# A change to a kernel

A Trainium2 kernel in raw Bass. Each change is traced through the code before it is run; then its result is given, and at the end why.

## The inputs

From the reference program:

~~~python
D_MODEL = 1024
BATCH = 1
SEQ = 256
DEPTH = 4
DEC_BATCH = 8
DEC_SEQ = 16
PAST_LEN = 128
CHUNK = 64
N_META = 16
N_MIXERS = 3
N_A = (DEPTH + N_MIXERS - 1) // N_MIXERS
N_B = (DEPTH + N_MIXERS - 2) // N_MIXERS
N_C = DEPTH // N_MIXERS
N_HEADS = 16
N_KV_HEADS = 4
HEAD_DIM = D_MODEL // N_HEADS
GROUP = N_HEADS // N_KV_HEADS
IDX_HEADS = 8
IDX_DIM = 64
TOP_K_MAX = 256
Q_BLOCK = 128
NEG_INF = -1e30
N_BUCKETS = 32
MAX_DISTANCE = 128
D_RNN = D_MODEL
LRU_BLOCKS = 4
LRU_BLOCK = D_RNN // LRU_BLOCKS
CONV_B = 4
LRU_C = 8.0
CONV_C = 3
D_FF = -(-8 * D_MODEL // (3 * 256)) * 256
RMS_EPS = 1e-6
kernel_name = "hybrid_dsa_rglru_shortconv_stream_step"
~~~

The reference program's inputs, by name, type and shape:

~~~text
x_prompt: float32 [1, 256, 1024]
x_sample: float32 [8, 16, 1024]
cache_k: float32 [2, 8, 128, 4, 64]
cache_v: float32 [2, 8, 128, 4, 64]
cache_kidx: float32 [2, 8, 128, 64]
state_h: float32 [1, 8, 1024]
state_conv_b: float32 [1, 8, 3, 1024]
state_conv_c: float32 [1, 8, 2, 1024]
meta_tokens: float32 [16, 1024]
rel_bias: float32 [32, 16]
norm_mix: float32 [4, 1024]
norm_ffn: float32 [4, 1024]
norm_final: float32 [1024]
a_wq: float32 [2, 1024, 1024]
a_wk: float32 [2, 1024, 256]
a_wv: float32 [2, 1024, 256]
a_wo: float32 [2, 1024, 1024]
a_wiq: float32 [2, 1024, 512]
a_wik: float32 [2, 1024, 64]
a_wiw: float32 [2, 1024, 8]
b_wy: float32 [1, 1024, 1024]
b_by: float32 [1, 1024]
b_wx: float32 [1, 1024, 1024]
b_bx: float32 [1, 1024]
b_conv_w: float32 [1, 4, 1024]
b_conv_b: float32 [1, 1024]
b_wr: float32 [1, 4, 256, 256]
b_br: float32 [1, 1024]
b_wi: float32 [1, 4, 256, 256]
b_bi: float32 [1, 1024]
b_lam: float32 [1, 1024]
b_wo: float32 [1, 1024, 1024]
b_bo: float32 [1, 1024]
c_win: float32 [1, 1024, 3072]
c_conv_w: float32 [1, 3, 1024]
c_wo: float32 [1, 1024, 1024]
f_wg: float32 [4, 1024, 2816]
f_wu: float32 [4, 1024, 2816]
f_wd: float32 [4, 2816, 1024]
~~~

## The kernel

This version passes the check below. Parts that the changes do not touch are left out, as marked.

~~~python
from contextlib import ExitStack
import numpy as np
import concourse.bass as bass
from concourse import mybir
F32 = mybir.dt.float32
F32R = mybir.dt.float32r
BF16 = mybir.dt.bfloat16
ALU = mybir.AluOpType
ACT = mybir.ActivationFunctionType
D = 1024
CH = D // 128
META, SEQ = 16, 256
NP_TOK = META + SEQ
NB, NQ, PAST = 8, 16, 128
# ... lines 15 to 33 left out
RING = 4
# ... lines 35 to 44 left out
def rec_unit(kind, m):
    k = REC.index((kind, m))
    return k, sum(1 for kd, _ in REC[:k] if kd != "g")
# ... lines 48 to 54 left out
def bucket_runs():
    ends = BUCKET_FROM[1:] + [REL + 1]
    runs = []
    for b, (lo, hi) in enumerate(zip(BUCKET_FROM, ends)):
# ... lines 59 to 68 left out
def core_groups(a):
    groups = []
    for gp in range(2):
        for t, r0 in ((0, 0), (0, 2), (1, 0), (1, 2)) if gp == 0 else ((0, 0), (1, 0), (0, 2), (1, 2)):
            groups.append([("prompt", gp, (t, gi, r)) for r in (r0, r0 + 1) for gi in range(2)])
        for half in range(2):
            groups.append([("sample", gp, 4 * half + b) for b in range(4)])
        if a == 0:
            groups.append([("meta", gp, 0)])
    return groups
GROUPS = [core_groups(a) for a in range(2)]
ITEMS = [[it for g in GROUPS[a] for it in g] for a in range(2)]
N_IT = [len(i) for i in ITEMS]
IB = [0, N_IT[0]]
GROUP_OF = [[g for g, its in enumerate(GROUPS[a]) for _ in its] for a in range(2)]
LAST = [[max(n for n, h in enumerate(GROUP_OF[a]) if h == g) for g in range(len(GROUPS[a]))] for a in range(2)]
GB = [0, len(GROUPS[0])]
PROMPT = [[n for n, it in enumerate(ITEMS[a]) if it[0] == "prompt"] for a in range(2)]
PB = [0, len(PROMPT[0])]
def buffer_of(a, g):
    return (g - len(GROUPS[a]) // 2 * GROUPS[a][g][0][1]) % 2
def turn_uses(a):
    at, k = [], 0
    for its in GROUPS[a]:
        kind, _, what = its[0]
        for s in range(len(its)):
            if kind == "meta" or (kind == "prompt" and what[0]):
# ... lines 96 to 103 left out
def slot_of(a, n):
    g = GROUP_OF[a][n]
    return n - (LAST[a][g] - len(GROUPS[a][g]) + 1)
def fours(a, g):
    return sum(len(its) == 4 for its in GROUPS[a][:g])
def fourth(a, k):
    return [g for g, its in enumerate(GROUPS[a]) if len(its) == 4][k]
FB = [0, fours(0, len(GROUPS[0]))]
SLOT_COL = (0, 256, 128, 384)
def samples(a, g):
    return sum(its[0][0] == 'sample' for its in GROUPS[a][:g])
SB = [0, samples(0, len(GROUPS[0]))]
def out_groups(a):
    og, k = [], 0
    for gp in range(2):
        for its in GROUPS[a]:
# ... lines 120 to 122 left out
            if kind == "prompt":
# ... lines 124 to 131 left out
LAG_NORM, LAG_TURN, LAG_COPY, LAG_PV, LAG_HI, LAG_LO = 1, 3, 4, 5, 6, 7
WO_TAIL = 9
Q_LATE = 8
def dense_steps(a):
    half = N_IT[a] // 2
    steps = [[] for _ in range(N_IT[a] + LAG_PV + 1)]
    for b in range(32):
        steps[b * (half + Q_LATE) // 32].append((b // 8, b % 8))
    first, last = half + Q_LATE, N_IT[a] + LAG_PV - 1
    for b in range(32):
        n = first + b * (last - first + 1) // (32 - WO_TAIL) if b < 32 - WO_TAIL else last + 1
        steps[n].append((4 + b // 8, b % 8))
    return steps
DENSE = [dense_steps(a) for a in range(2)]
OPENING = (11, 18, 20, 22)
def step_of(a, k, b):
    return next(n for n, blocks in enumerate(DENSE[a]) if (k, b) in blocks)
def program(nc, w_all, x_t, params, consts, rel_t, st_b, st_h, st_c, ck_t, cki_t, cv,
            y_t, k_t, v_t, ki_t, h_o, cb_o, cc_o):
    ctx = ExitStack()
    with ctx:
        cursor = [nc.sbuf_base if not callable(nc.sbuf_base) else nc.sbuf_base()]
        cursor[0] = (cursor[0] + 63) // 64 * 64
        def at(name, shape, dt, offset):
            return nc.alloc_sbuf_tensor_at(name, shape, dt, offset=offset)
# ... lines 157 to 171 left out
        def sem(name):
            return ctx.enter_context(nc.semaphore(name))
# ... lines 174 to 180 left out
        w_hi, w_lo = sb("w_hi", [128, RING, 1024], F32R), sb("w_lo", [128, RING, 1024], F32R)
# ... lines 182 to 214 left out
        R = Region(rh, hbytes)
# ... lines 216 to 226 left out
        few_t = at("few_t", [128, 512], F32, R.at + 4096)
        assert R.at + 6144 <= R.end
        ki_s = R.sb("ki_s", [128, NB, KEYS_S])
        R = Region(rb, buf_bytes)
# ... lines 231 to 234 left out
        NR = 4
# ... lines 236 to 244 left out
        R = Region(rtemp, 4 * T * 4)
        NL = 5
# ... lines 247 to 252 left out
        R = Region(rh, hbytes)
# ... lines 254 to 262 left out
        R = Region(rh, hbytes)
# ... lines 264 to 268 left out
        bank = [ctx.enter_context(nc.psum_tensor(f"bank{n}", [128, 512], F32)) for n in range(8)]
# ... lines 270 to 282 left out
        silu_ready = sem("silu_ready")
        hid_ready = sem("hid_ready")
        hid_hi = sem("hid_hi")
        in_x = [sem(f"in_x{n}") for n in range(CH // 2)]
        in_par, in_small, in_rel, in_cache = sem("in_par"), sem("in_small"), sem("in_rel"), sem("in_cache")
        in_bias = sem("in_bias")
        zeroed, ZEROED = sem("zeroed"), 6 + NL
        scores_copied = sem("scores_copied")
        half_done = sem("half_done")
        first_done = sem("first_done")
        set_up = sem("set_up")
        consts_made = sem("consts_made")
        pool_set = sem("pool_set")
        rel_out = sem("rel_out")
        step = sem("step")
        y_out = sem("y_out")
        out_sem = sem("out_sem")
        aux_done = sem("aux_done")
        aux_ready = sem("aux_ready")
        sc_done = sem("sc_done")
        relu_done = sem("relu_done")
        summed = sem("summed")
        wsum_done = sem("wsum_done")
        masks = sem("masks")
        vt_done, vt_ready = sem("vt_done"), sem("vt_ready")
        lg_done, lg_ready = sem("lg_done"), sem("lg_ready")
        ex_done, pn_ready, biased_ready = sem("ex_done"), sem("pn_ready"), sem("biased_ready")
        tr_done = sem("tr_done")
        pt_copied = sem("pt_copied")
# ... lines 312 to 318 stand in the diff
        rows_set, tap_ready = sem("rows_set"), sem("tap_ready")
        xc_fed = sem("xc_fed")
        gate_out = sem("gate_out")
        th_ready, decays = sem("th_ready"), sem("decays")
        q_ready, sqrt_ready = sem("q_ready"), sem("sqrt_ready")
        h0_ready, xs_ready = sem("h0_ready"), sem("xs_ready")
        tail, yh_ready, hy_hi = sem("tail"), sem("yh_ready"), sem("hy_hi")
        hist = sem("hist")
        gated = sem("gated")
        gained = sem("gained")
        sq_in, part_sq = sem("sq_in"), sem("part_sq")
        last_sq, front_sq, front_x, diag_ready = sem("last_sq"), sem("front_sq"), sem("front_x"), sem("diag_ready")
        rows_twice, row_copied, y_pool = sem("rows_twice"), sem("row_copied"), sem("y_pool")
        rows_out = sem("rows_out")
        y_ready = sem("y_ready")
        def width(item):
            kind, _, what = item
            return (KEYS_A, KEYS_B)[what[0]] if kind == "prompt" else KEYS_S if kind == "sample" else META
        def turned(item):
            kind, _, what = item
            if kind == "prompt":
                return [META, META + 128] if what[0] else [META]
            return [0]
        def dense_bank(a, k):
            return bank[(TILE0[LAYER_OF_A[a]] + 13 + k % 2) % 4]
        def logit_bank(a, n):
            return bank[(TILE0[LAYER_OF_A[a]] + 15 + n % 2) % 4]
        def few_upto(a, n):
            return 4 * FB[a] + sum(ITEMS[a][i][0] != "meta" for i in range(n + 1))
        def few_turned(a, g):
            kind, gp, what = GROUPS[a][g][0]
            t = pt[gp][buffer_of(a, g)]
            return t[:, 2, 384:512] if kind == "prompt" and what[0] else t[:, 1, 128:256]
        def uses_upto(a, g):
            return UB[a] + USE[a][LAST[a][g]][0] + 1
# ... lines 354 to 378 left out
        def out_views(a, g, dst):
            kind, gp, what = GROUPS[a][g][0]
            ps = bank[6 + OUT[a][g][0] % 2]
            rows = [slice(0, 64), slice(64, 128)]
            h = slice(4 * gp, 4 * gp + 4)
            if kind == "prompt":
                c = META + 128 * what[0]
                return [(ps[:, 0:512].rearrange("p (r q) -> p r q", r=4), dst[:, h, c:c + 128])]
            if kind == "sample":
                c = S0 + NQ * what
                return [(ps[rows[gi], :].rearrange("p (b1 b2 g r q) -> p g r b2 b1 q", b1=2, b2=2, g=2, r=4)[:, gi, :, b2],
                         dst[rows[gi], h, c:c + 64].rearrange("p r (b2 b1 q) -> p r b2 b1 q", b2=2, b1=2)[:, :, b2])
                        for gi in range(2) for b2 in range(2)]
            return [(ps[rows[gi], 64 * gi:64 * gi + 64].rearrange("p (r q) -> p r q", r=4), dst[rows[gi], h, 0:META])
                    for gi in range(2)]
        def backwards(v):
            n = v.shape[-1]
            return bass.AP(v.tensor, offset=v.offset + n - 1, ap=[list(v.ap[0]), [-1, n]])
        block = ctx.enter_context(nc.Block())
        @block.sync
        def _(sp):
            def load(i, u, k):
# ... lines 401 to 403 left out
                src = w_all[u] if i is None else w_all[bass.ds(i * k + u, 1)].rearrange("o p n -> (o p) n")
                sp.dma_start(raw[:, s, :], src).then_inc(raw_in[s], 16)
# ... lines 406 to 412 left out
            for dst, src in ((cst, consts), (stb, st_b), (sth, st_h), (stc, st_c)):
                sp.dma_start(dst[:], src).then_inc(in_small, 16)
# ... lines 415 to 422 left out
            def load_halves(w):
                for n in range(8):
# ... lines 425 to 427 left out
                    src = w_all[m:m + 2, :, c:c + 512].rearrange("o p n -> p o n")
                    sp.dma_start(raw[:, u % RING, :].rearrange("p (o n) -> p o n", o=2), src).then_inc(raw_in[u % RING], 16)
# ... lines 430 to 440 left out
        def _(pool):
            pool.memset(ones[:], 1.0).then_inc(pool_set, 1)
            pool.memset(eps_c[:], EPS).then_inc(pool_set, 1)
            def zeros_of_scores():
                for v in (w_blk, kiz, qi_blk):
                    pool.memset(v[:], 0.0).then_inc(zeroed, 1)
            def zeros_of_core():
                for v in (kz[:], q_blk[:]):
                    pool.memset(v, 0.0).then_inc(zeroed, 1)
            def load_core(a):
                pool.dma_start(bias_p[:], bass.AP(scratch.tensor, offset=RELW - 1 - (REL - META - 128) - (NP_TOK - 1),
                                                  ap=[[1, 128], [RELW, HEADS], [1, NP_TOK]])).then_inc(in_bias, 16)
                for pr in range(2):
                    pool.dma_start(bias_s[:, pr, :], bass.AP(scratch.tensor, offset=8 * pr * RELW + RELW - 1 - (REL - PAST) - (KEYS_S - 1),
                                   ap=[[RELW, 8], [1, NQ], [1, KEYS_S]])).then_inc(in_bias, 16)
                    pool.dma_start(bias_m[:, pr, :], bass.AP(scratch.tensor, offset=8 * pr * RELW + RELW - 1 - REL - (META - 1),
# ... lines 457 to 474 left out
            def histories(rows, first, step_, width, n):
                v = rows[:, :, first - width:first]
                return bass.AP(v.tensor, offset=v.offset, ap=[list(v.ap[0]), list(v.ap[1]), [step_, n], [1, width]])
            def rows_of_core(a):
                pool.wait_ge(in_bias, 96 * (a + 1))
                pool.wait_ge(vt_done, a + 1)
                pool.memset(few_t[:], 0.0).then_inc(zeroed, 1)
                def biased(j):
                    _, gp, (t, gi, r) = ITEMS[a][PROMPT[a][j]]
                    keys = width(ITEMS[a][PROMPT[a][j]])
# ... lines 485 to 489 left out
                def few_keys(n):
                    kind, gp, _ = ITEMS[a][n]
                    if kind == "meta":
                        return
                    f, s = fours(a, GROUP_OF[a][n]), slot_of(a, n)
                    if f >= 2:
                        pool.wait_ge(tr_done, UB[a] + USE[a][LAST[a][fourth(a, f - 2)]][0] + 1)
                    pool.wait_ge(rinv_ready, IB[a] + n + 1)
                    c = 0 if kind == "prompt" else PAST
# ... lines 499 to 559 left out
            for v in lg:
                pool.memset(v[:], 0.0).then_inc(zeroed, 1)
            for l in range(DEPTH):
                if l in LAYER_OF_A:
                    a = LAYER_OF_A.index(l)
                    if a:
# ... lines 566 to 570 left out
                        for v in lg:
                            pool.memset(v[:], 0.0).then_inc(zeroed, 1)
# ... lines 573 to 575 left out
                    for gi in range(2):
                        rows = slice(64 * gi, 64 * gi + 64)
                        pool.dma_start(k_t[a][rows, :, 0:NP_TOK], kz[rows, gi, :, :]).then_inc(out_sem, 16)
# ... lines 579 to 601 left out
        def _(pe):
            def unit(i, u, k, blocks, rhs, c0, ps, first, last, fed_from=None, cols=128, done=True, half=None, after=None):
# ... lines 604 to 610 left out
                for n, (b, kc) in enumerate(blocks):
# ... lines 612 to 615 left out
                    wh, wl = (w[:, s, b * 128:b * 128 + cols] for w in (w_hi, w_lo))
# ... lines 617 to 621 left out
                    elif half is not None and n == len(blocks) - 1:
# ... lines 623 to 658 left out
            def attention(l, a):
# ... lines 660 to 678 left out
                for n, c in enumerate((META, META + 128, S0)):
# ... lines 680 to 691 left out
                def score(k):
# ... lines 693 to 699 left out
                    elif k < 12:
# ... lines 701 to 703 left out
                    elif k % 2 == 0 and k < 28:
# ... lines 705 to 710 left out
                    elif k == 29:
# ... lines 712 to 719 left out
                def values_by_token():
# ... lines 721 to 723 left out
                    for n in range(5):
                        for ch in range(2):
                            col = 256 * (n % 2) + 128 * ch
                            if n < 2:
                                src = v_f[:, ch, META + 128 * n:META + 128 * n + 128]
                            else:
                                src = v_p[:, ch, 4 * (n - 2):4 * (n - 2) + 4, :].rearrange("p b k -> p (b k)")
                            mm = pe.transpose(bank[5 + n // 2][:, col:col + 128], src, ident)
# ... lines 732 to 740 left out
                def dense(k, b):
# ... lines 742 to 755 left out
                    wh, wl = (w[:, u % RING, 128 * b:128 * b + 128] for w in (w_hi, w_lo))
# ... lines 757 to 761 left out
                    elif k >= 4 and b == 3:
                        mm.then_inc(half_done, 1)
                def logits(n):
                    kind, gp, what = ITEMS[a][n]
                    keys = width(ITEMS[a][n])
# ... lines 767 to 771 left out
                    if kind == "prompt":
# ... lines 773 to 775 left out
                    elif kind == "sample":
# ... lines 777 to 785 left out
                def turn(n):
                    k, h, ends = USE[a][n]
                    g, s = GROUP_OF[a][n], slot_of(a, n)
                    if h == 0:
                        if k >= 2:
                            pe.wait_ge(pt_copied, UB[a] + k - 1)
# ... lines 792 to 796 left out
                    for i, c in enumerate(turned(ITEMS[a][n])):
# ... lines 798 to 800 left out
                        pe.wait_ge(few_ready, 4 * FB[a] + 4 * f + 4)
                        mm = pe.transpose(ps[:, 256:384], few[f % 2][:], ident)
                    if ends:
                        mm.then_inc(tr_done, 1)
                def values(g):
                    kind, gp, what = GROUPS[a][g][0]
                    p = pt[gp][buffer_of(a, g)]
                    og, ends = OUT[a][g]
                    pe.wait_ge(pt_copied, uses_upto(a, g))
                    if og >= 2:
                        pe.wait_ge(o_ready, OB[a] + og - 1)
                    ps = bank[6 + og % 2]
                    if kind == "prompt":
                        col = 128 * what[2]
                        for i in range(2 if what[0] else 1):
                            for gi in range(2):
                                v = 64 * (2 * gp + gi)
                                pe.matmul(ps[64 * gi:64 * gi + 64, col:col + 256], v_tok[:, i, v:v + 64],
                                          p[:, i, 256 * gi:256 * gi + 256], start=(i == 0), stop=False)
                        pe.wait_ge(v_meta_ready, a + 1)
                        for s in range(4):
                            gi, c = s % 2, col + 128 * (s // 2)
                            v = 64 * (2 * gp + gi)
                            mm = pe.matmul(ps[64 * gi:64 * gi + 64, c:c + 128], v_meta[:, s, v:v + 64], few_turned(a, g),
                                           start=False, stop=(s >= 2))
                    elif kind == "sample":
                        pe.wait_ge(in_bias, 96 * (a + 1))
                        for n, (_, _, b) in enumerate(GROUPS[a][g]):
                            for gi in range(2):
# ... lines 830 to 836 stand in the diff
                            mm = pe.matmul(half(ps[rows, :]), v_tok[:, 2 + what // 4, v:v + 64], half(few_t[:]), start=False, stop=True)
                    else:
                        mm = pe.matmul(ps[:, 0:128], v_meta[0:META, 0, 128 * gp:128 * gp + 128], p[0:META, 0, 0:128],
                                       start=True, stop=True)
                    mm.then_inc(pv_done, 1)
                for n in range(N_IT[a] + LAG_PV + 1):
                    if n < N_IT[a]:
                        logits(n)
                    for k, b in DENSE[a][n]:
                        dense(k, b)
                    if 0 <= n - LAG_TURN < N_IT[a]:
                        turn(n - LAG_TURN)
                    for g, e in enumerate(LAST[a]):
                        if e + LAG_PV == n:
                            values(g)
                pe.wait_ge(o_ready, OB[a] + N_OUT[a])
                pe.wait_ge(lg_ready, IB[a] + N_IT[a])
                for m in range(8):
                    j, u = 25 + m, u0 + 21 + m // 2
                    pe.wait_ge(evacuated, t0 + (j - 1 if m < 2 else j - 3))
                    unit(None, u, 0, [(4 * (m % 2) + b, 4 + b) for b in range(4)], (b_hi, b_lo), c0, bank[(t0 + j) % 4],
                         True, True, done=(m % 2 == 1), half=(first_done if m % 2 == 0 else None))
            def recurrent(l):
                u0, t0, f = UNIT0[l], TILE0[l], FED[l]
                for k, (kind, m) in enumerate(REC):
                    if kind == "g":
                        pe.wait_ge(xc_fed, 2 * m + 2)
                        if not m:
                            pe.wait_ge(rstd_ready, 2 * l + 1)
# ... lines 866 to 886 left out
                u0, t0, f = UNIT0[l], TILE0[l], FED[l]
                project(l, u0, t0, 6, (a_hi, a_lo), 0, f["in"], 2 * l)
                project(l, u0 + 24, t0 + 24, 2, (b_hi, b_lo), 0, f["v"])
            pe.wait_ge(pool_set, 1)
            for _ in range(WARM_UP):
                pe.matmul(bank[7][:, 0:128], ones[:], ones[:], start=True, stop=True)
            attention(0, 0)
            ffn(0)
            recurrent(1)
            ffn(1)
            conv(2)
            ffn(2)
            attention(3, 1)
            ffn(3)
            tile_of = lambda v, c: v[:, META + 128 * c:META + 128 * c + 128]
            pe.wait_ge(acc_ready, acc_count(8, CH - 1))
            for c in range(3):
                pe.matmul(bank[4][:, 8 * c:8 * c + 8], tile_of(sqsum, c), ones[:, 0:8], start=(c == 0), stop=False)
            for _ in range(TAIL_BUSY):
                pe.matmul(bank[7][:, 0:128], ones[:], ones[:], start=True, stop=True)
            pe.wait_ge(front_sq, 1)
            for c in range(2):
                pe.matmul(bank[4][:, 8 * c:8 * c + 8], tile_of(gate_s, c), ones[:, 0:8], start=False, stop=False)
            pe.wait_ge(last_sq, 1)
            pe.matmul(bank[4][:, 16:24], tile_of(gate_s, 2), ones[:, 0:8], start=False, stop=True).then_inc(ss_done, 1)
            for _ in range(TAIL_BUSY):
                pe.matmul(bank[7][:, 0:128], ones[:], ones[:], start=True, stop=True)
            for c in range(3):
                pe.wait_ge(diag_ready, c + 1)
# ... lines 916 to 926 stand in the diff
            act.dma_start(x[:, 1, :], x_t[:, 1, :]).then_inc(in_second, 16)
            act.dma_start(x[:, 4:6, :], x_t[:, 4:6, :]).then_inc(in_x[2], 16)
            def split(i, k, u):
                if i is None and u >= NU:
                    return
                s = u % RING
                if u >= RING:
                    act.wait_ge(unit_used, aff(i, k, u - RING + 1))
                act.wait_ge(raw_in[s], aff(i, 4 * k, 16 * (u // RING + 1)))
                nc.scalar.activation(w_hi[:, s, :], raw[:, s, :], ACT.Copy).then_inc(hi_ready, 1)
            def normed(n, m, tile, dst, g):
                if tile is not None:
                    act.wait_ge(evacuated, tile + 1)
                nc.scalar.activation(dst[:, m, :], x[:, m, :], ACT.Copy, scale=par[:, g, m:m + 1]).then_inc(xhi, 1)
            tables = [-1]
            def table(func):
                tables[0] += 1
                nc.scalar.activation(warm[:, tables[0]:tables[0] + 1], ones[:, 0:1], func)
            def rms(n):
                if n == 0:
                    act.wait_ge(pool_set, 2)
                act.wait_ge(ss_done, n + 1)
                nc.scalar.activation(std[:], bank[4][:, 0:T], ACT.Sqrt, bias=eps_c[:], scale=1.0 / D).then_inc(std_ready, 1)
            def residual(l, u_end, tile, dst, g):
                table(ACT.Sqrt)
                for m in range(CH):
                    for u in range(u_end[m][0], u_end[m][1]):
                        split(None, 0, u + AHEAD)
                    if dst is not None:
                        normed(None, m, tile + m, dst, g)
                    elif g == P_NFIN:
# ... lines 958 to 961 left out
                        nc.scalar.activation(yg[:, m, :], x[:, m, :], ACT.Copy, scale=par[:, g, m:m + 1]).then_inc(gained, 1)
# ... lines 963 to 970 left out
            def ffn(l):
# ... lines 972 to 975 left out
                with act.Fori(0, FCH // 2) as i:
                    for j in range(2):
# ... lines 978 to 982 left out
                        dst = h_hi[:, bass.ds(i * 2 + j, 1), c0:T].rearrange("p o t -> p (o t)")
                        nc.scalar.activation(dst, hid_s[:, c0:T], ACT.Copy).then_inc(hid_hi, 1)
# ... lines 985 to 987 left out
            def attention(l, a):
# ... lines 989 to 993 left out
                def relu(r):
                    act.wait_ge(sc_done, 20 * a + r + 1)
                    src = bank[6 + r % 2]
# ... lines 997 to 1005 left out
                        keys = KEYS_S
                        dst = relu_s[r - 12][:]
                    nc.scalar.activation(dst, src[:, 0:keys], ACT.Relu).then_inc(relu_done, 1)
                for j, (lo, hi) in zip((5, 6, 7, 8), ((0, 8), (8, 14), (14, 18), (18, 20))):
                    split(None, 0, u0 + j + AHEAD)
                    for r in range(lo, hi):
                        relu(r)
                for j in (9, 10, 11, 12):
                    split(None, 0, u0 + j + AHEAD)
                    if j == 10 and a == 0:
                        act.wait_ge(set_up, 1)
                        nc.scalar.activation(small[:, 2, :], small[:, 1, :], ACT.Exp, scale=-1.0).then_inc(set_up, 1)
                def exp(n):
                    keys = width(ITEMS[a][n])
                    act.wait_ge(lg_ready, IB[a] + n + 1)
                    b8 = n % 8
                    nc.scalar.activation(lg[n % NL][:, 0:keys], lg[n % NL][:, 0:keys], ACT.Exp, bias=nmx[:, b8:b8 + 1],
                                         scale=-1.0, accum_out=esum[:, b8:b8 + 1]).then_inc(ex_done, 1)
                def copies(n):
                    k = USE[a][n][0]
                    kind, gp, what = ITEMS[a][n]
                    g, s = GROUP_OF[a][n], slot_of(a, n)
                    p, ps = pt[gp][buffer_of(a, g)], bank[4 + k % 2]
                    act.wait_ge(tr_done, UB[a] + k + 1)
                    if g >= 2:
                        act.wait_ge(pv_done, GB[a] + g - 1)
                    if gp and buffer_of(a, g):
                        act.wait_ge(unit_used, u0 + 17)
                    tiles = 3 if s == 3 else 2
# ... lines 1035 to 1043 stand in the diff
                    act.wait_ge(vt_ready, a + 1)
                    for s in range(4):
                        ins = nc.scalar.activation(v_meta[:, s, :], bank[6][:, 0:256], ACT.Copy,
                                                   scale=cst[:, C_BSEL + 2 * s:C_BSEL + 2 * s + 1])
                    ins.then_inc(v_meta_ready, 1)
                def high(g):
                    act.wait_ge(pv_done, GB[a] + g + 1)
                    if g < 2:
                        act.wait_ge(out_sem, 16 * OUTS[l])
                    for src, dst in out_views(a, g, b_hi):
                        ins = nc.scalar.activation(dst, src, ACT.Copy)
                    ins.then_inc(o_hi, 1)
                start = [step_of(a, k, 0) for k in range(8)]
                for n in range(N_IT[a] + LAG_HI):
                    if 0 <= n - LAG_COPY < N_IT[a] and USE[a][n - LAG_COPY][2]:
                        copies(n - LAG_COPY)
                    for g, e in enumerate(LAST[a]):
                        if e + LAG_HI == n and OUT[a][g][1]:
                            high(g)
                    if n < N_IT[a]:
                        exp(n)
                    if n == 2:
                        values_of_meta()
                    for k in range(8):
                        if start[k] == n:
                            split(None, 0, u0 + 13 + k + AHEAD)
                residual_pairs(u0 + 21, t0 + 25, a_hi, P_NFFN + l)
            def recurrent(l):
                u0, t0 = UNIT0[l], TILE0[l]
# ... lines 1073 to 1080 left out
                def high(m):
                    act.wait_ge(conv_ready, m + 1)
                    nc.scalar.activation(b_hi[:, m, :], xc[:, m, :], ACT.Copy).then_inc(conv_hi, 1)
                def gate(w):
                    act.wait_ge(unit_used, u0 + rec_unit("g", w)[0] + 1)
                    for half in range(2):
                        m = 2 * w + half
                        for g, dst in enumerate((a_r, ti)):
# ... lines 1089 to 1104 left out
                def merged_high(m):
                    act.wait_ge(yh_ready, m + 1)
                    nc.scalar.activation(b_hi[:, m, :], y_b[:, m, :], ACT.Copy).then_inc(hy_hi, 1)
# ... lines 1108 to 1124 left out
            def conv(l):
                u0, t0 = UNIT0[l], TILE0[l]
                rms(2 * l)
                for m in range(CH):
# ... lines 1129 to 1131 left out
                    nc.scalar.activation(b_hi[:, m, :], hid_s[:], ACT.Copy).then_inc(conv_hi, 1)
# ... lines 1133 to 1139 left out
            nc.scalar.activation(w_hi[:, 0, 0:512], raw[:, 0, 0:512], ACT.Copy).then_inc(first_hi, 1)
            act.wait_ge(in_second, 16)
            normed(None, 1, None, a_hi, P_NMIX)
            nc.scalar.activation(w_hi[:, 0, 512:1024], raw[:, 0, 512:1024], ACT.Copy).then_inc(hi_ready, 1)
# ... lines 1144 to 1162 left out
            nc.scalar.activation(silu_s[:, 0:T - META], bank[6][:, 0:T - META], ACT.Copy).then_inc(row_copied, 1)
# ... lines 1164 to 1169 left out
        def _(dve):
            steps = [0]
            def chain(ins):
                steps[0] += 1
                ins.then_inc(step, 1)
                dve.wait_ge(step, steps[0])
            def split(i, k, u):
# ... lines 1177 to 1180 left out
                nc.vector.tensor_tensor(w_lo[:, s, :], raw[:, s, :], w_hi[:, s, :].bitcast(F32), ALU.subtract).then_inc(lo_ready, 1)
# ... lines 1182 to 1191 left out
            def scaled(dst, ps, c0=0, rows=128, src=None):
                src = ps[0:rows, 0:T - c0] if src is None else src
                return nc.vector.tensor_tensor(dst, src, rstd[0:rows, c0:T], ALU.mult)
# ... lines 1195 to 1225 left out
            def ffn(l):
                u0, t0, c0 = UNIT0[l] + MIX[l], TILE0[l] + MIXT[l], C0[l]
                rms(2 * l + 1)
                with dve.Fori(0, FCH // 2) as i:
                    for j in range(2):
# ... lines 1231 to 1241 left out
                        m = bass.ds(i * 2 + j, 1)
# ... lines 1243 to 1247 left out
            def attention(l, a):
                u0, t0 = UNIT0[l], TILE0[l]
                c0 = C0[l]
                rows = [slice(0, 64), slice(64, 128)]
# ... lines 1252 to 1260 left out
                scaled(kiw[0:72, :], ps, rows=72).then_inc(evacuated, 1)
                def indexer_q(j):
                    ps = tile(1 + j)
                    if j == 0:
                        dve.wait_ge(zeroed, ZEROED * a + 3)
                    nc.vector.tensor_tensor(qi_t[:, j, :], ps[:, 0:SEQ], rstd[:, META:S0], ALU.mult)
                    for par_, p in enumerate(rows):
                        c = 64 * par_ + NQ * j
                        ins = nc.vector.tensor_tensor(qi_blk[p, :, c:c + NQ], streams(ps[p, SEQ:T - META]), streams(rstd[p, S0:T]), ALU.mult)
                    ins.then_inc(evacuated, 1)
# ... lines 1271 to 1273 left out
                for par_, p in enumerate(rows):
                    ins = nc.vector.tensor_copy(kiz[p, par_, :], kiw[0:64, 0:NP_TOK])
                ins.then_inc(aux_ready, 1)
                for par_ in range(2):
                    ins = nc.vector.tensor_tensor(
# ... lines 1279 to 1281 left out
                ins.then_inc(aux_ready, 1)
                nc.vector.tensor_copy(ki_s[0:64, :, PAST:KEYS_S], streams(kiw[0:64, S0:T]))
                nc.vector.tensor_copy(ki_s[64:128, :, PAST:KEYS_S], streams(kiw[0:64, S0:T])).then_inc(step, 1)
                steps[0] += 1
# ... lines 1286 to 1290 left out
                for odd in range(2):
                    ins = nc.vector.tensor_tensor(
# ... lines 1293 to 1295 left out
                ins.then_inc(aux_ready, 1)
# ... lines 1297 to 1299 left out
                def sums(r):
# ... lines 1301 to 1305 left out
                    for n, h in enumerate(heads):
                        src = relu_p[s % NR][:, keys * n:keys * n + keys]
                        if h == 0:
                            ins = nc.vector.tensor_scalar(w, src, w_tok[:, t, 0:1], None, ALU.mult)
                        else:
                            ins = nc.vector.scalar_tensor_tensor(out=w, in0=src, scalar=w_tok[:, t, h:h + 1], in1=w,
                                                                 op0=ALU.mult, op1=ALU.add)
                        if n < len(heads) - 1:
                            chain(ins)
                    ins.then_inc(summed, 1)
# ... lines 1316 to 1322 left out
                def mask_made(t):
                    nc.vector.tensor_scalar(mask[t][:], work[t][:], TAKEN, MASKED, ALU.not_equal, ALU.mult).then_inc(masks, 1)
                def keys_out(k):
                    ps = done(5 + k)
                    if k == 0:
                        dve.wait_ge(zeroed, ZEROED * a + 4)
                    if k < 2:
                        for gi, p in enumerate(rows):
                            nc.vector.tensor_tensor(kz[p, gi, k, :], ps[p, 0:S0], rstd[p, 0:S0], ALU.mult)
                        nc.vector.tensor_tensor(k_s[:, :, k, PAST:KEYS_S], streams(ps[:, S0:T]), streams(rstd[:, S0:T]),
                                                ALU.mult).then_inc(evacuated, 1)
                    else:
                        scaled(v_f[:, k - 2, :], ps).then_inc(evacuated, 1)
                def queries(dst, src, r):
                    return nc.vector.scalar_tensor_tensor(out=dst, in0=src, scalar=HD ** -0.5, in1=r, op0=ALU.mult, op1=ALU.mult)
                def queries_out(m, ps):
                    if m == 0:
                        dve.wait_ge(zeroed, ZEROED * a + 5)
                    gp, r = m // 4, m % 4
                    queries(q_t[:, m, :], ps[:, META - c0:S0 - c0], rstd[:, META:S0])
                    for gi, p in enumerate(rows):
                        c = 64 * gi + NQ * r
                        if not c0:
                            queries(q_blk[p, gp, NB, c:c + NQ], ps[p, 0:META], rstd[p, 0:META])
                        ins = queries(q_blk[p, gp, 0:NB, c:c + NQ], streams(ps[p, S0 - c0:T - c0]), streams(rstd[p, S0:T]))
                    ins.then_inc(evacuated, 1)
                def values_out():
                    dve.wait_ge(vt_done, a + 1)
# ... lines 1351 to 1366 stand in the diff
                    nc.vector.tensor_copy(v_p[:, :, 0:4, 0:META], v_f[:, :, 0:META].rearrange("p c (o q) -> p c o q", o=1)
                                          .to_broadcast([128, 2, 4, META])).then_inc(v_spread, 1)
                split(None, 0, u0 + 5 + AHEAD)
                for r in range(8):
                    sums(r)
                if a == 0:
                    constants()
                admitted(0)
                keys_out(0)
                split(None, 0, u0 + 6 + AHEAD)
                for r in range(8, 12):
                    sums(r)
                admitted(1)
                for _ in range(2):
                    take(0)
                keys_out(1)
                split(None, 0, u0 + 7 + AHEAD)
                for _ in range(4):
                    take(0)
                keys_out(2)
                split(None, 0, u0 + 8 + AHEAD)
                for _ in range(2):
                    take(0)
                mask_made(0)
                keys_out(3)
                spread()
                split(None, 0, u0 + 9 + AHEAD)
                for _ in range(3):
# ... lines 1395 to 1397 left out
                for _ in range(2):
# ... lines 1399 to 1406 left out
                for _ in range(2):
# ... lines 1408 to 1411 left out
                dve.wait_ge(zeroed, ZEROED * a + 5 + NL)
                def reduced(n):
                    kind, gp, what = ITEMS[a][n]
                    keys = width(ITEMS[a][n])
# ... lines 1416 to 1419 left out
                    if kind == "prompt":
# ... lines 1421 to 1423 left out
                        bias = bm[j % 3][:, 0:keys]
                    elif kind == "sample":
                        bias = backwards(bias_s[:, gp, :])
                    else:
                        bias = backwards(bias_m[:, gp, :])
                    nc.vector.tensor_tensor_reduce(lg[n % NL][:, 0:keys], logit_bank(a, n)[:, 0:keys], bias, -1.0, 3.0e38,
                                                   ALU.add, ALU.min, nmx[:, n % 8:n % 8 + 1]).then_inc(lg_ready, 1)
                def normalise(n):
                    kind, gp, what = ITEMS[a][n]
                    dve.wait_ge(ex_done, IB[a] + n + 1)
                    b8 = n % 8
                    nc.vector.reciprocal(rinv[:, b8:b8 + 1], esum[:, b8:b8 + 1]).then_inc(rinv_ready, 1)
                    dve.wait_ge(rinv_ready, IB[a] + n + 1)
                    row = lg[n % NL][:, META:width(ITEMS[a][n])] if kind == "prompt" else lg[n % NL][:, 0:PAST]
                    nc.vector.tensor_scalar(row, row, rinv[:, b8:b8 + 1], None, ALU.mult).then_inc(pn_ready, 1)
                def low(g):
                    dve.wait_ge(o_hi, OB[a] + OUT[a][g][0] + 1)
                    for (src, dst), (_, hi) in zip(out_views(a, g, b_lo), out_views(a, g, b_hi)):
                        ins = nc.vector.tensor_tensor(dst, src, hi.bitcast(F32), ALU.subtract)
                    ins.then_inc(o_ready, 1)
                def half_out(m):
                    if m % 2:
                        dve.wait_ge(unit_used, u0 + 17 + m // 2 + 1)
                    else:
                        dve.wait_ge(half_done, 4 * a + m // 2 + 1)
                    xm = x[:, m, c0:T]
                    nc.vector.tensor_tensor(xm, dense_bank(a, 4 + m)[:, 0:T - c0], xm, ALU.add).then_inc(evacuated, 1)
                start = [step_of(a, k, 0) for k in range(8)]
                ends = [step_of(a, k, 7) for k in range(4)] + [step_of(a, 4 + m // 2, 4 * (m % 2) + 3) for m in range(8)]
# ... lines 1453 to 1461 stand in the diff
                        low(len(LAST[a]) - 1)
                    for k in range(12):
                        if ends[k] + 1 == n:
                            if k < 4:
                                dve.wait_ge(unit_used, u0 + 13 + k + 1)
                                queries_out(4 + k, dense_bank(a, k))
                            else:
                                half_out(k - 4)
                    for g, e in enumerate(LAST[a]):
                        if e + LAG_LO == n < N_IT[a] + LAG_LO - 1 and OUT[a][g][1]:
                            low(g)
                    if n in OPENING:
                        split(None, 0, u0 + 12 + OPENING.index(n) + AHEAD)
                    for k in range(len(OPENING) - 1, 8):
                        if start[k] + 1 == n:
                            split(None, 0, u0 + 13 + k + AHEAD)
                    if n == 2:
                        take(1)
                    if n == 3:
                        mask_made(1)
                    if n in (4, 6, 8, 10, 12):
                        take(2)
                    if n == 13:
                        mask_made(2)
                dve.wait_ge(evacuated, t0 + 25)
                residual_pairs(u0 + 21, lambda m: bank[(t0 + 25 + m) % 4], c0, FIRST0[l], P_NFFN + l)
            def recurrent(l):
                u0, t0 = UNIT0[l], TILE0[l]
                rows = lambda v: v.rearrange("p (b w) -> p b w", b=NB)
                def copy_out(k, kind, m):
# ... lines 1492 to 1497 left out
                    else:
                        nc.vector.tensor_tensor(xe[:, m, 3:XC_P], ps[:, 0:S0], rstd[:, 0:S0], ALU.mult)
                        nc.vector.tensor_tensor(rows(xe[:, m, XC_P:XCW])[:, :, 3:XC_S], rows(ps[:, S0:T]), rows(rstd[:, S0:T]),
                                                ALU.mult).then_inc(evacuated, 1)
                def taps(m):
# ... lines 1503 to 1511 left out
                    nc.vector.scalar_tensor_tensor(out=rows(xc[:, m, S0:T]), in0=rows(xe[:, m, XC_P:XCW])[:, :, 3:XC_S], scalar=cw(3),
                                                   in1=rows(cv[:, XC_P:XCW])[:, :, 0:NQ], op0=ALU.mult, op1=ALU.add).then_inc(conv_ready, 1)
# ... lines 1514 to 1518 left out
                def recur(m0):
                    pair = (m0, m0 + 1)
                    first = lambda m: rows(xc[:, m, S0:T])[:, :, 0]
# ... lines 1522 to 1525 left out
                    for n, m in enumerate(pair):
# ... lines 1527 to 1529 left out
                    for n, m in enumerate(pair):
# ... lines 1531 to 1557 left out
            def conv(l):
# ... lines 1559 to 1561 left out
                rows = lambda v: v.rearrange("p (b w) -> p b w", b=NB)
                for m in range(CH):
                    nc.vector.tensor_copy(rows(ce[:, m, CC_P:CCW])[:, :, 0:2], stc[:, m, :, :])
                for m in range(CH):
# ... lines 1566 to 1573 left out
                    nc.vector.tensor_tensor(rows(ce[:, m, CC_P:CCW])[:, :, 2:CC_S], rows(gate_s[:, S0:T]), rows(up_s[:, S0:T]),
# ... lines 1575 to 1583 left out
                    chain(nc.vector.scalar_tensor_tensor(out=rows(cc2[:, S0:T]), in0=rows(ce[:, m, CC_P:CCW])[:, :, 2:CC_S], scalar=cw(2),
                                                         in1=rows(cc1[:, CC_P:CCW])[:, :, 0:NQ], op0=ALU.mult, op1=ALU.add))
# ... lines 1586 to 1593 left out
            def constants():
# ... lines 1595 to 1602 left out
                nc.vector.tensor_copy(
                    sel_b[:].rearrange("p b (r q) -> p b r q", r=8),
                    bass.AP(cst[:].tensor, offset=cst[:, C_ID:C_ID + 128].offset,
                            ap=[list(cst[:].ap[0]), [NQ, NB], [0, 8], [1, NQ]])).then_inc(consts_made, 1)
# ... lines 1607 to 1627 left out
            nc.vector.tensor_tensor(w_lo[:, 0, 0:512], raw[:, 0, 0:512], w_hi[:, 0, 0:512].bitcast(F32), ALU.subtract).then_inc(first_lo, 1)
# ... lines 1629 to 1631 left out
            nc.vector.tensor_tensor(w_lo[:, 0, 512:1024], raw[:, 0, 512:1024], w_hi[:, 0, 512:1024].bitcast(F32),
# ... lines 1633 to 1640 left out
            for n, m in enumerate((0, 2, 4, 6)):
# ... lines 1642 to 1674 left out
def _units(a):
    units = []
    for l in range(DEPTH):
# ... lines 1678 to 1684 left out
        elif l % 3 == 1:
# ... lines 1686 to 1701 left out
def kernel(**inputs):
# ... lines 1703 to 1716 left out
    ins = {
# ... lines 1718 to 1729 left out
    ins = {k: np.ascontiguousarray(v) for k, v in ins.items()}
# ... lines 1731 to 1735 left out
    args = {k: nc.dram_tensor(f"in_{k}", v.shape, mybir.dt.from_np(v.dtype), kind="ExternalInput").ap() for k, v in ins.items()}
    args |= {k: nc.dram_tensor(f"out_{k}", s, F32, kind="ExternalOutput").ap() for k, s in outs.items()}
    program(nc, **args)
    got = run(nc, [{f"in_{k}": v for k, v in ins.items()}], core_ids=[0]).results[0]
# ... lines 1740 to 1746 left out
    p, s = slice(0, NP_TOK), slice(NP_TOK, T)
# ... lines 1748 to 1752 left out
~~~

## The check

Each version is built for the chip and then run in the instruction-level simulator with its race detector on. The run must end, and the outputs must be finite and agree with the reference within bounds. A version can fail by a data race, a semaphore race, a deadlock, NaN or inf, wrong values, a read of memory that it has not written, or a refusal by the build. The simulator fills memory that was never written with NaN and refuses most reads of bytes that still belong to an earlier tile.

## Change 1, to the kernel above

~~~diff
--- before.py
+++ after.py
@@ -312,7 +312,7 @@
         pv_done = sem("pv_done")
         first_hi, first_lo, in_second = sem("first_hi"), sem("first_lo"), sem("in_second")
         few_ready, v_spread, rinv_ready = sem("few_ready"), sem("v_spread"), sem("rinv_ready")
-        few_spread, v_meta_ready = sem("few_spread"), sem("v_meta_ready")
+        v_meta_ready = sem("v_meta_ready")
         o_hi, o_ready = sem("o_hi"), sem("o_ready")
         conv_ready, conv_hi = sem("conv_ready"), sem("conv_hi")
         gelu_ready, xb_ready = sem("gelu_ready"), sem("xb_ready")
@@ -830,7 +830,6 @@
                                 rows, v = slice(64 * gi, 64 * gi + 64), 64 * (2 * gp + gi)
                                 cols = slice(SLOT_COL[n] + 64 * gi, SLOT_COL[n] + 64 * gi + 64)
                                 pe.matmul(ps[rows, cols], v_c[:, b, v:v + 64], p[:, 0, cols], start=(n == 0), stop=False)
-                        pe.wait_ge(few_spread, SB[a] + samples(a, g) + 1)
                         for gi in range(2):
                             rows, v = slice(64 * gi, 64 * gi + 64), 64 * (2 * gp + gi)
                             half = lambda t: t.rearrange("p (s g c) -> p g s c", s=4, g=2)[:, gi]
@@ -916,11 +915,6 @@
                 mm = pe.matmul(bank[5][:, 128 * c:128 * c + 128], ones[:], up_s[:, 128 * c:128 * c + 128], start=True, stop=True)
             mm.then_inc(rows_out, 1)
             pe.matmul(bank[6][:, 0:T - META], ones[:], up_s[:, 0:T - META], start=True, stop=True).then_inc(rows_twice, 1)
-            over = lambda steps: bass.AP(w_lo[:].tensor, offset=w_lo[:].offset, ap=[list(w_lo[:].ap[0])] + steps)
-            for line, turns in ((4, 2), (4, 4), (4, 10), (4, 20), (4, 50), (8, 2), (8, 5), (8, 25), (16, 5)):
-                for _ in range(3):
-                    pe.matmul(bank[7][:, 0:400], w_hi[:, 0, 0:128], over([[line, turns], [line * turns, 400 // (line * turns)], [1, line]]),
-                              start=True, stop=True)
         @block.scalar
         def _(act):
             act.dma_start(x[:, 0, :], x_t[:, 0, :]).then_inc(in_x[0], 16)
@@ -1035,9 +1029,21 @@
                     src = ps[:, 0:128 * tiles].rearrange("p (i q) -> p i q", i=tiles)
                     if kind == "prompt" and what[0]:
                         nc.scalar.activation(p[:, 0:tiles, SLOT_COL[s]:SLOT_COL[s] + 128], src, ACT.Copy).then_inc(pt_copied, 1)
-                    elif kind != "meta":
+                    elif kind == "prompt":
                         halves = p[:, 0:2, :].rearrange("p i (c q) -> p (i c) q", q=256)
                         nc.scalar.activation(halves[:, 0:tiles, 128 * (s // 2):128 * (s // 2) + 128], src, ACT.Copy).then_inc(pt_copied, 1)
+                    elif kind == "sample":
+                        halves = p[:, 0, :].rearrange("p (c q) -> p c q", q=256)
+                        ins = nc.scalar.activation(halves[:, :, 128 * (s // 2):128 * (s // 2) + 128], src[:, 0:2, :], ACT.Copy)
+                        if s == 3:
+                            if samples(a, g) == 0:
+                                act.wait_ge(zeroed, ZEROED * (a + 1))
+                            else:
+                                act.wait_ge(pv_done, GB[a] + max(h for h in range(g) if GROUPS[a][h][0][0] == "sample") + 1)
+                            for slot in range(4):
+                                rows = slice(32 * slot, 32 * slot + 32)
+                                ins = nc.scalar.activation(few_t[rows, SLOT_COL[slot]:SLOT_COL[slot] + 128], ps[rows, 256:384], ACT.Copy)
+                        ins.then_inc(pt_copied, 1)
                     else:
                         nc.scalar.activation(p[0:META, 0, 0:128], ps[0:META, 0:128], ACT.Copy).then_inc(pt_copied, 1)
                 def values_of_meta():
@@ -1351,16 +1357,6 @@
                     nc.vector.tensor_copy(v_tok[:, 0:2, :].rearrange("p t c -> p (t c)"), bank[5][:])
                     nc.vector.tensor_copy(v_tok[:, 2, :], bank[6][:, 256:512])
                     nc.vector.tensor_copy(v_tok[:, 3, :], bank[7][:, 0:256]).then_inc(vt_ready, 1)
-                def few_out(g):
-                    dve.wait_ge(pt_copied, uses_upto(a, g))
-                    dve.wait_ge(zeroed, ZEROED * (a + 1))
-                    if samples(a, g):
-                        dve.wait_ge(pv_done, GB[a] + max(h for h in range(g) if GROUPS[a][h][0][0] == "sample") + 1)
-                    turned = few_turned(a, g)
-                    for s in range(4):
-                        rows = slice(32 * s, 32 * s + 32)
-                        ins = nc.vector.tensor_copy(few_t[rows, SLOT_COL[s]:SLOT_COL[s] + 128], turned[rows, :])
-                    ins.then_inc(few_spread, 1)
                 def spread():
                     dve.wait_ge(evacuated, t0 + 9)
                     nc.vector.tensor_copy(v_p[:, :, 4:12, 0:NQ], v_f[:, :, S0:T].rearrange("p c (b q) -> p c b q", b=NB)).then_inc(v_spread, 1)
@@ -1453,9 +1449,6 @@
                 for n in range(N_IT[a] + LAG_LO):
                     if n < N_IT[a]:
                         reduced(n)
-                    for g, e in enumerate(LAST[a]):
-                        if e + LAG_COPY == n and ITEMS[a][e][0] == "sample":
-                            few_out(g)
                     if 0 <= n - LAG_NORM < N_IT[a]:
                         normalise(n - LAG_NORM)
                     if n == N_IT[a] + LAG_LO - 1:
~~~

### Trace

1. The hunks, in order.
   - Semaphores: `few_spread` goes; `v_meta_ready` stays.
   - PE `values`, sample branch: the wait on `few_spread` goes. It stood before the matmuls that read `few_t`.
   - PE tail: 27 matmuls into `bank[7][:, 0:400]` go. They read `w_hi` and a view of `w_lo`, and no increment was attached.
   - ACT `copies`: the prompt t=0 branch is split from the sample branch. The sample branch writes tiles 0 and 1 to `p[:, 0, :]`, and at slot 3 writes four blocks of `few_t` straight from `ps[rows, 256:384]`, under a wait on `zeroed` or `pv_done`.
   - DVE: `few_out` goes, with its waits on `pt_copied`, `zeroed` and `pv_done`.
   - DVE loop: the call of `few_out` goes.

2. Shapes of the new copy. A sample item turns one tile (`turned` gives `[0]`), and the halves formula shows slots paired, so `copies` runs at s=1 and s=3.
   - At s=1, `tiles` = 2 and `src` is [128, 2, 128].
   - At s=3, `tiles` = 3 and `src[:, 0:2, :]` has the same shape.
   - The destination is `halves[:, :, 128*(s//2):...]`, with c=2 blocks of 256. s=1 fills columns 0–127 and 256–383; s=3 fills 128–255 and 384–511.
   - The old view `(i c)` had entries 0 and 1 at those same places. The sample reader `p[:, 0, cols]` uses SLOT_COL 0, 256, 128, 384, so it is fully covered.

3. Does any reader still want old tile 2, at `p[:, 1, 128:256]`? The old view's entry 2 is i=1, c=0, so s=3 put it there, and `few_turned` for a sample named it. Only `few_out` used that for samples. The remaining caller is the prompt branch of `values`. For t=0 the prompt branch in `copies` still writes entry 2 at s=3, and for t=1 it writes `p[:, 2, 384:512]`. Each prompt group writes its own copy before its `pt_copied`, so no stale bytes are read.

4. Contents of `few_t`. The old chain copied `ps[:, 256:384]` to `p`, then rows 32s..32s+31 to columns SLOT_COL[s]..+127. The new chain reads `ps[rows, 256:384]` and writes the same rows and columns. PE fills the source in `pe.transpose(ps[:, 256:384], few[f % 2][:], ident)` before `tr_done`, which ACT awaits at `UB[a] + k + 1`. ScalarE may read PSUM and write SBUF, partition starts 0, 32, 64 and 96 agree on both sides, and each block is [32, 128]. The operands are legal and the values identical.

5. Can ACT write before the Pool memset? For the first sample group `samples(a, g) == 0`, and ACT waits for `ZEROED * (a + 1)`: 11, then 22. The count per layer is 3 (`w_blk`, `kiz`, `qi_blk`) + 2 (`kz`, `q_blk`) + 1 (`few_t`) + 5 (`lg`) = 11, so the whole set must be in. For later groups the same ACT queue has already passed that wait. The off-diagonal zeros come from that memset and stay untouched.

6. Can PE read `few_t` early, now that `few_spread` is gone? `values` still begins with `pe.wait_ge(pt_copied, uses_upto(a, g))`, that is, the count after the group's last use. In the new branch `ins` is rebound by the four block copies, and `ins.then_inc(pt_copied, 1)` hangs on the fourth. The Trainium skill calls the ScalarE queue strict FIFO and says engine-attached updates fire on completion. The last block's increment therefore stands behind the `p` copy and the other three. The memset reaches PE through ACT's own wait. Each use still gives one increment, so the numbering of `pt_copied` holds.

7. Can ACT overwrite `few_t` while PE reads the previous sample group? With a=0, the groups of gp 0 are four prompts (0–3), samples 4 and 5, and meta 6; gp 1 has samples 11 and 12.
   - g=5: the wait is `pv_done` ≥ 0+4+1 = 5, which follows `values(4)`.
   - g=11: the maximum is 5, so 6.
   - g=12: 12.
   
   PE runs `values` in group order, and its increment sits on the last `few_t` matmul. For a=1 the first sample write waits for 22; Pool made that memset after `vt_done` ≥ 2, issued by PE after all its layer-0 reads. Ordered.

8. Can the turn bank be refilled during the new reads? `turn` for use k waits for `pt_copied` ≥ UB+k−1, so use k−2 must be fully copied, its block reads included, since the increment is on the last. Bank 4+k%2 is shared only by uses two apart. No PSUM overlap arises there.

9. Does ACT's new wait close a cycle? LAST[4] = 19 and LAST[5] = 23. ACT meets the wait in `copies(23)` at step 27; PE supplies it in `values(4)` at step 24.
   - `values(4)` needs group 4's copies, made at ACT step 23.
   - It also needs `o_ready` for the output two before it, whose `high` runs well earlier.
   - PE's `turn(21)` at step 24 needs `normalise(21)`, at DVE step 22, and `exp(21)`, at ACT step 21.
   - Logits and dense work up to step 24 lean on exponentials and splits issued before ACT step 27.
   
   Nothing PE needs up to step 24 comes from ACT at or after the wait. Groups 11 and 12 repeat the spacing. The `zeroed` wait at step 23 rests on Pool's `few_t` memset, which follows `in_bias` and `vt_done`, before its per-row work. No cycle.

10. What did the removed DVE waits also protect? `low` still waits for `o_hi`, which follows ACT's wait for `pv_done`. DVE no longer touches `pt` or `few_t`. A later DVE write into the shared `rh` region follows PE work issued after every `values`, and PE holds the ACT writes through `pt_copied`. The internals of `reduced` (lines 1416–1419) are left out and unchanged.

11. The PE tail: the deleted matmuls were the last PE instructions, wrote bank 7 only and carried no increment. The printed tail copies `bank[6]`, signalled by `rows_twice`, which stays. Dropping them removes no awaited signal.

12. The riskiest new access is ACT's write into the single `few_t` while PE may still be reading it for the previous sample group; the `pv_done` wait closes it, and `pt_copied` on the fourth copy closes the opposite direction. No fault was found, so the forecast is that it passes.

Verdict before the run: it passes the check (chance of passing: 92 in 100).

### Result

The version passed the check.

## Why change 1 passed

A near version failed with a data race:

~~~text
PsumBankConflict: PSUM bank conflict (core 0): PE WRITE(bank5) and the earlier Activation READ(bank5) both use PSUM bank 5, partitions 0-31, and nothing orders them: the earlier instruction is Activation instruction #121 and engine PE is only synchronized with Activation instructions through #120.
Prior Instruction I-7661 : ACT Activation wait:S[pv_done]>=5 out=[dt.float32@few_t_110_set:[[512, 32], [1, 128]]] in=[dt.float32@bank5_set+256:[[512, 32], [1, 128]], 0, 1, 0] func=ActivationFunctionType.Copy 
[cut]
~~~

From that version to this one:

~~~diff
--- before.py
+++ after.py
@@ -313,5 +313,5 @@
         first_hi, first_lo, in_second = sem("first_hi"), sem("first_lo"), sem("in_second")
         few_ready, v_spread, rinv_ready = sem("few_ready"), sem("v_spread"), sem("rinv_ready")
-        few_spread, v_meta_ready = sem("few_spread"), sem("v_meta_ready")
+        v_meta_ready = sem("v_meta_ready")
         o_hi, o_ready = sem("o_hi"), sem("o_ready")
         conv_ready, conv_hi = sem("conv_ready"), sem("conv_hi")
@@ -831,5 +831,4 @@
                                 cols = slice(SLOT_COL[n] + 64 * gi, SLOT_COL[n] + 64 * gi + 64)
                                 pe.matmul(ps[rows, cols], v_c[:, b, v:v + 64], p[:, 0, cols], start=(n == 0), stop=False)
-                        pe.wait_ge(few_spread, SB[a] + samples(a, g) + 1)
                         for gi in range(2):
                             rows, v = slice(64 * gi, 64 * gi + 64), 64 * (2 * gp + gi)
@@ -1036,5 +1035,5 @@
                     elif kind == "sample":
                         halves = p[:, 0, :].rearrange("p (c q) -> p c q", q=256)
-                        nc.scalar.activation(halves[:, :, 128 * (s // 2):128 * (s // 2) + 128], src[:, 0:2, :], ACT.Copy).then_inc(pt_copied, 1)
+                        ins = nc.scalar.activation(halves[:, :, 128 * (s // 2):128 * (s // 2) + 128], src[:, 0:2, :], ACT.Copy)
                         if s == 3:
                             if samples(a, g) == 0:
@@ -1045,5 +1044,5 @@
                                 rows = slice(32 * slot, 32 * slot + 32)
                                 ins = nc.scalar.activation(few_t[rows, SLOT_COL[slot]:SLOT_COL[slot] + 128], ps[rows, 256:384], ACT.Copy)
-                            ins.then_inc(few_spread, 1)
+                        ins.then_inc(pt_copied, 1)
                     else:
                         nc.scalar.activation(p[0:META, 0, 0:128], ps[0:META, 0:128], ACT.Copy).then_inc(pt_copied, 1)
~~~

The fragile place is the PSUM bank that ACT now reads five times at slot 3 of a sample group: once for `halves`, then four times as `ps[rows, 256:384]`. PE may refill that bank two uses later, and in `turn` the printed guard is `pe.wait_ge(pt_copied, UB[a] + k - 1)`.

In this version `ins.then_inc(pt_copied, 1)` follows the four block copies, so the count includes the last of them. The Trainium skill states that ScalarE's queue is strict FIFO and that an engine-attached update fires on completion. One increment therefore covers all five reads, and also the `few_t` writes that `values` consumes after its own `pt_copied` wait.

The near version put `pt_copied` on the `halves` copy and `few_spread` on the last block. Its message fits: PE is synchronized through Activation #120, likely the `halves` copy, while #121 reads `bank5` at offset 256 into `few_t` with `pv_done>=5`, which is the wait of group 5. The PE write is cut from the message; it is likely the next `turn` on bank 5, since `values` met `few_spread` only later. The deciding rule is the message's own: a PE write and an ACT read of one bank and partitions need an order.

The trace in hindsight. The forecast was right. Step 8 decided it: it placed the block reads before the increment that `turn` awaits, which is the point where the near version broke. Step 6 closed the `few_t` read the same way.

Recounted: ZEROED 6+5 = 11; LAST[4] = 19 and LAST[5] = 23; group 5's wait 0+4+1 = 5, which the near message also shows; 9×3 = 27 deleted matmuls.

Step 2's pairing at s=1 and s=3 rests on the left-out body of `turn_uses`. Step 9 rests partly on unseen waits in `turn`, and step 10 on unseen later users of `rh`. The pass settles the cycle and these orders in the simulator; the chip was not run.

To carry over. When extra ScalarE reads of a PSUM bank are added to a copy, check that the increment TensorE awaits before refilling that bank sits on the last read or on a later ScalarE activation, not on the first copy.
